# A change to a kernel

A Trainium2 kernel in raw Bass. Each change is traced through the code before it is run; then its result is given, and at the end why.

## The inputs

From the reference program:

~~~python
D_MODEL = 1024
BATCH = 1
SEQ = 256
DEPTH = 2
CHUNK = 64
Q_BLOCK = 128
EPS = 1e-6
N_A_LAYERS = DEPTH // 2
N_B_LAYERS = DEPTH - N_A_LAYERS
A_HEADS = 6
A_HEAD_DIM = 128
A_WIDTH = A_HEADS * A_HEAD_DIM
CONV_K = 4
B_HEADS = 6
QK_NOPE = 128
QK_ROPE = 64
V_HEAD = 128
Q_LORA = 256
KV_LORA = 256
B_WIDTH = B_HEADS * V_HEAD
ROPE_THETA = 10000.0
N_MEM = 256
MEM_HEADS = 4
MEM_HEAD_DIM = 64
MEM_WIDTH = MEM_HEADS * MEM_HEAD_DIM
D_FF = 2816
MIX_WIDTH = A_WIDTH + MEM_WIDTH
A_IN = 4 * A_WIDTH + 2 * A_HEADS + MEM_WIDTH
B_IN = Q_LORA + MEM_WIDTH
DEPTH_2 = 1
SSM_EXPAND = 2
SSM_D_INNER = SSM_EXPAND * D_MODEL
SSM_HEAD_DIM = 64
SSM_HEADS = SSM_D_INNER // SSM_HEAD_DIM
SSM_GROUPS = 8
SSM_HEADS_PER_GROUP = SSM_HEADS // SSM_GROUPS
SSM_STATE = 128
SSM_CONV = 4
SSM_CHUNK = 128
SSM_CONV_DIM = SSM_D_INNER + 2 * SSM_GROUPS * SSM_STATE
ATT_HEADS = 8
ATT_HEAD_DIM = 128
ATT_WIDTH = ATT_HEADS * ATT_HEAD_DIM
MOBA_BLOCK = 256
MOBA_TOPK = 3
N_BRANCHES = 2
LN_EPS = 1e-5
def setup_inputs(seed=0):
    out = dict(first_inputs(seed))
    for name, value in second_inputs(seed + 1).items():
        if name != "x":
            out[name + "_2"] = value
    for name, value in third_inputs(seed + 2).items():
        if name != "x":
            out[name + "_3"] = value
    return out
def setup_inputs(seed=0):
    import zlib
    import numpy as np
    out = dict(_drawn_inputs(seed))
    spreads = {}
    factors = {'mem_norm': 7.171,
     'b_q_norm': 6.995,
     'kv_in_norm': 4.39,
     'kv_lat_norm': 4.418,
     'ffn_norm_3': 6.903,
     'mix_norm_3': 22.776,
     'b_scale_3': 3.243}
    for name, (base, spread) in spreads.items():
        noise = np.random.default_rng([zlib.crc32(name.encode()), seed]).standard_normal(out[name].shape)
        drawn = base * np.exp(spread * noise) if base else spread * noise
        out[name] = __import__('jax').numpy.asarray(drawn.astype(out[name].dtype))
    for name, factor in factors.items():
        out[name] = (out[name] * factor).astype(out[name].dtype)
    return out
~~~

## The kernel

This version passes the check below. Parts that the changes do not touch are left out, as marked.

~~~python
from contextlib import ExitStack, contextmanager
import numpy as np
import concourse.bass as bass
from concourse import mybir
F32 = mybir.dt.float32
F32R = mybir.dt.float32r
I32 = mybir.dt.int32
ALU = mybir.AluOpType
ACT = mybir.ActivationFunctionType
AX_X = mybir.AxisListType.X
P = 128
D = 1024
T = 256
NT = T // P
DC = D // P
# ... lines 16 to 19 left out
SLOTS = 5
LEAD = 3
EPS, LN_EPS, RMS_EPS = 1e-6, 1e-5, 1e-5
ALPHA = 2.0 ** 0.25
CH = 64
NH = 6
DK = 128
MEM = 256
MH, MD = 4, 64
ROPE = 64
LAT = 256
GRP = 8
HPG = 4
SH = GRP * HPG
# ... lines 34 to 38 left out
CONSTS = {}
# ... lines 40 to 43 left out
    CONSTS[_name] = (_at, _at + _cols)
# ... lines 45 to 67 left out
    put("epsilon", np.tile(np.array([EPS, 1e-5]), (P, 1)))
# ... lines 69 to 72 left out
class Count:
    def __init__(self, sem):
        self.sem, self.base, self.sent = sem, 0, 0
    def __call__(self, n):
        return self.sem, self.base + n
    def up(self, by=1):
        self.sent += by
        return self.sem, by
class Core:
    def __init__(self, nc, ctx, A):
        self.nc, self.ctx, self.A = nc, ctx, A
        self.semaphores, self.named = {}, 0
        self.block = None
        self.wl = self.sb("weights_lo", [P, SLOTS, SLOT], F32R)
        self.raw = nc.alloc_sbuf_tensor_at("weights_raw", [P, SLOTS, SLOT], F32, offset=nc.sbuf_base - SLOTS * SLOT * 4)
        self.wh = self.sb("weights_hi", [P, SLOTS, SLOT], F32R)
        self.const = self.sb("const", [P, CONST_COLS])
        self.x = self.sb("x", [P, NT, D])
        self.h = self.sb("h", [P, DC, T])
        self.hi = self.sb("input_hi", [P, DC, T], F32R)
        self.lo = self.sb("input_lo", [P, DC, T], F32R)
        self.acc = ctx.enter_context(nc.psum_tensor("acc", [P, 4, 512], F32))
        self.work = ctx.enter_context(nc.psum_tensor("work", [P, 4, 512], F32))
        self.root, self.rstd = self.sb("root", [P, 2 * NT]), self.sb("inverse_root", [P, T + NT])
        self.half = self.sb("half_inverse_root", [P, NT])
# ... lines 98 to 100 left out
        self.rounded = ctx.enter_context(nc.semaphore("weights_rounded"))
        self.split = ctx.enter_context(nc.semaphore("weights_split"))
        self.used = ctx.enter_context(nc.semaphore("weights_used"))
        self.banks = self.count_of("output_bank_complete")
        self.quarters, self.added = self.lasting("quarters_complete"), self.lasting("residual_added")
        self.feeds = self.norms = self.row_feeds = 0
        self.turned, self.fed_hi, self.fed = (self.lasting("input_" + s) for s in ("turned", "rounded", "split"))
        self.squared, self.rooted, self.inverse, self.spread, self.summed, self.ready = (
            self.lasting("input_" + s) for s in ("squared", "rooted", "inverse", "diagonal", "row_summed", "row_ready"))
# ... lines 110 to 115 stand in the diff
    def lasting(self, name):
        return Count(self.ctx.enter_context(self.nc.semaphore(name)))
    def sb(self, name, shape, dt=F32):
        return self.ctx.enter_context(self.fresh(name, shape, dt))
    def fresh(self, name, shape, dt):
        self.named += 1
        return self.nc.sbuf_tensor(f"{name}_{self.named}", shape, dt)
    def c(self, name):
        a, b = CONSTS[name]
        return self.const[:, a:b]
    def count_of(self, name):
        if name not in self.semaphores:
            self.semaphores[name] = Count(self.ctx.enter_context(self.nc.semaphore(name)))
        return self.semaphores[name]
# ... lines 130 to 134 left out
    def stage(self, items=0, join=False):
        first = self.taken
# ... lines 137 to 148 left out
    def rows(self, w, r0, kc):
        self.items.append(([(slice(0, w.shape[1]), w[r0:r0 + kc * P, :].rearrange("(k p) n -> p k n", p=P))], kc, w.shape[1], None))
    def halves(self, gate, up, g0, u0, k0, gain):
        parts = [(slice(j * FSTEP, (j + 1) * FSTEP), w[k0 * P:(k0 + 4) * P, c0:c0 + FSTEP].rearrange("(k p) n -> p k n", p=P))
                 for j, (w, c0) in enumerate(((gate, g0), (up, u0)))]
        self.items.append((parts, 4, 2 * FSTEP, None if gain is None else (gain, k0)))
    def raw_item(self, n):
        _, kc, cols, _ = self.items[n]
        return self.raw[:, n % SLOTS, 0:kc * cols]
# ... lines 158 to 165 stand in the diff
            parts, kc, _, _ = self.items[n]
            landed = self.landed[n % SLOTS]
            for cols, src in parts:
                sp.dma_start(self.raw_item(n).rearrange("p (k n) -> p k n", k=kc)[:, :, cols], src).then_inc(*landed.up(16))
            self.landing.append(landed.sent)
            self.issued += 1
    def round_weights(self, act, upto):
        upto = min(upto, self.taken + LEAD)
        while self.n_rounded < min(len(self.items), upto):
# ... lines 175 to 177 left out
            act.wait_ge(self.landed[n % SLOTS].sem, self.landing[n])
            if gain is None:
                last = self.nc.scalar.activation(self.wh[:, n % SLOTS, 0:kc * cols], raw, ACT.Copy)
            else:
                g = self.g[gain[0]]
                for k in range(kc):
                    last = self.nc.scalar.activation(hi[:, k, :], raw[:, k * cols:(k + 1) * cols], ACT.Copy,
                                                     scale=g[:, gain[1] + k:gain[1] + k + 1])
            last.then_inc(self.rounded, 1)
            self.n_rounded += 1
    def split_weights(self, dve, upto):
        upto = min(upto, self.taken + LEAD)
        while self.n_split < min(len(self.items), upto):
            n = self.n_split
            _, kc, cols, gain = self.items[n]
            raw, hi, lo = self.raw_item(n), self.item(n)[0], self.item(n)[1]
            dve.wait_ge(self.rounded, n + 1)
# ... lines 195 to 203 left out
            last.then_inc(self.split, 1)
            self.n_split += 1
    def arrived(self, pe, n):
        pe.wait_ge(self.split, n + 1)
    def project(self, pe, n, out, pair, before=None):
        wh, wl = self.item(n)
        hi, lo = pair
# ... lines 211 to 213 left out
        if before is None:
            order = [(m, k) for m in range(parts) for k in range(kc)]
        else:
            order = [(m, k) for k0 in range(0, kc, 4) for m in range(parts) for k in range(k0, min(k0 + 4, kc))]
# ... lines 218 to 227 left out
    def accumulate(self, pe, n, pair, first, last_item):
        wh, wl = self.item(n)
        hi, lo = pair
        kc = wh.shape[1]
        self.arrived(pe, n)
        order = [(m, k) for m in range(DC) for k in range(kc)] if last_item else \
# ... lines 234 to 245 left out
        wh, wl = self.item(n)
        hi, lo = pair
# ... lines 248 to 258 left out
        wh, wl = self.item(n)
        hi, lo = pair
# ... lines 261 to 272 left out
        wh, wl = self.item(n)
        hi, lo = pair
        t, half = q
        kc, ts, cols = wh.shape[1], slice(t * P, (t + 1) * P), slice(half * 512, (half + 1) * 512)
# ... lines 277 to 284 left out
        order = tail.order
# ... lines 286 to 306 left out
        t, half = q
# ... lines 308 to 317 left out
BY_TOKENS = ((0, 0), (0, 1), (1, 0), (1, 1))
BY_HALVES = ((0, 0), (1, 0), (0, 1), (1, 1))
class Feed:
    def __init__(self, K, src, order, gain=None, norm=False, row=False):
        self.K, self.src, self.order, self.gain, self.norm, self.row = K, src, order, gain, norm, row
        self.turns_left = 4
    def begin(self, ready, late=False):
        K = self.K
        self.late = late
        self.ready = ready
        self.n, K.feeds = K.feeds, K.feeds + 1
# ... lines 329 to 336 left out
        K = self.K
        t, half = self.order[i]
# ... lines 339 to 343 left out
            last = K.nc.tensor.transpose(self.bank(i)[:, c * P:(c + 1) * P], self.src[:, t, at:at + P], K.c("ident"))
# ... lines 345 to 347 left out
        K, nc = self.K, self.K.nc
        t, half = self.order[i]
        act.wait_ge(*K.turned(4 * self.n + i + 1))
        ts = slice(t * P, (t + 1) * P)
# ... lines 352 to 361 left out
        K, nc = self.K, self.K.nc
        t, half = self.order[i]
        dve.wait_ge(*K.fed_hi(4 * self.n + i + 1))
        ts = slice(t * P, (t + 1) * P)
# ... lines 366 to 376 left out
        K, nc = self.K, self.K.nc
# ... lines 378 to 388 left out
        K, nc = self.K, self.K.nc
# ... lines 390 to 395 left out
            nc.vector.tensor_tensor(K.diag[:, :, :], K.c("ident").unsqueeze(1).to_broadcast([P, NT, P]),
                                    self.rcol.unsqueeze(2).to_broadcast([P, NT, P]), ALU.mult).then_inc(*K.spread.up())
# ... lines 398 to 403 left out
        K = self.K
# ... lines 405 to 408 left out
        K = self.K
# ... lines 410 to 433 left out
        self.K, self.feed, self.order = K, feed, feed.order
    def begin(self):
        K = self.K
        self.at, self.quarter_at = K.added.sent, K.quarters.sent
        at = self.at
        self.feed.begin(lambda i: K.added(at + i + 1))
# ... lines 440 to 444 left out
        K, feed = self.K, self.feed
# ... lines 446 to 453 left out
        K, feed = self.K, self.feed
# ... lines 455 to 465 left out
class NormTail:
    early = False
    order = BY_TOKENS
    def __init__(self, K, feed, gain, bias=None, first_tokens=False):
        self.K, self.feed, self.rows = K, feed, [v for v in (gain, bias) if v is not None]
# ... lines 471 to 473 left out
    def begin(self):
        K = self.K
        self.at, self.quarter_at = K.added.sent, K.quarters.sent
        self.normed_at, self.centred_at = K.normed.sent, K.centred.sent
        self.rooted, self.step = (K.count_of("residual_" + s) for s in ("rooted", "step"))
        if self.feed:
            self.feed.begin(lambda i: K.normed(self.normed_at + i + 1), late=True)
    def sync_part(self, sp):
        K = self.K
# ... lines 483 to 485 left out
        for i, row in enumerate(self.rows):
# ... lines 487 to 489 left out
        K, nc, feed = self.K, self.K.nc, self.feed
# ... lines 491 to 502 left out
    def vector_part(self, dve, last_item, alpha, scale_of):
        K, nc, feed = self.K, self.K.nc, self.feed
# ... lines 505 to 535 left out
        def split(t):
            if feed:
                feed.split_quarter(dve, 2 * t)
                feed.split_quarter(dve, 2 * t + 1)
# ... lines 540 to 554 left out
class Input:
    def __init__(self, K, src, chunks=DC, pair=None):
        self.K, self.src, self.chunks = K, src, chunks
        self.hi, self.lo = pair or (K.hi, K.lo)
        self.before = 0
        self.rounded, self.split = K.count_of("source_rounded"), K.count_of("source_split")
    def round_chunk(self, act, c):
        if c == 0:
            self.before = self.rounded.sent
        self.K.nc.scalar.activation(self.hi[:, c % DC, :], self.src[:, c, :], ACT.Copy).then_inc(*self.rounded.up())
    def split_chunk(self, dve, c):
        dve.wait_ge(*self.rounded(self.before + c + 1))
        self.K.nc.vector.tensor_tensor(self.lo[:, c % DC, :], self.src[:, c, :], self.hi[:, c % DC, :].bitcast(F32),
                                       ALU.subtract).then_inc(*self.split.up())
# ... lines 569 to 574 left out
    def before_chunk(self, pe, k):
        pe.wait_ge(*self.split(k + 1))
# ... lines 577 to 582 left out
def plan_ffn(K, gate, up, g0, u0, down, gain):
# ... lines 584 to 588 left out
    K.rows(down, (NF - 1) * FSTEP, 2)
def plan_rows(K, w):
    for r in range(0, w.shape[0], 2 * P):
        K.rows(w, r, 2)
# ... lines 593 to 604 stand in the diff
    groups = [([name], v.rearrange("(c p) -> c p", p=P)) for name, v in vectors]
    for names, v in ((["ffn1_0", "ffn1_1"], A["ffn1_norm"]), (["mix_0", "mix_1"], A["mix_norm"]),
                     (["ffn2_0", "ffn2_1"], A["ffn2_norm"]), (["mix3_0", "mix3_1"], A["mix_norm_3"]),
                     (["ffn3_00", "ffn3_01", "ffn3_10", "ffn3_11"], A["ffn_norm_3"].rearrange("a b d -> (a b) d")),
                     ([f"conv_a{k}" for k in range(4)], A["a_conv"][0]), ([f"conv_s{k}" for k in range(4)], A["conv_w_2"])):
        groups.append((names, v.rearrange("n (c p) -> (n c) p", p=P)))
    K.g, pieces, at = {}, [], 0
    for names, v in groups:
# ... lines 613 to 616 left out
        while done < n:
            k = min(n - done, P - (at + done) % P)
            pieces.append(((at + done) // P, (at + done) % P, k, v[done:done + k, :]))
# ... lines 620 to 690 stand in the diff
                                                ("squared", "summed", "rooted", "inverse", "normed"))
    sq = K.h if squares is None else squares
    with ExitStack() as e, K.stage() as (block, _):
        wide_root = e.enter_context(K.fresh("wide_root", [P, 2, T], F32))
        @block.sync
        def _(sp):
            K.load_weights(sp)
        @block.scalar
        def _(act):
            for c in range(0, chunks, 2):
                nc.scalar.activation(sq[:, c:c + 2, :], src[:, c:c + 2, :], ACT.Square).then_inc(*squared.up())
            act.wait_ge(*summed(1))
            nc.scalar.activation(wide_root[:, 0, :], K.acc[:, 0, 0:T], ACT.Sqrt, bias=K.c("epsilon")[:, 0:1],
                                 scale=1.0 / (chunks * P)).then_inc(*rooted.up())
        @block.tensor
        def _(pe):
            for c in range(chunks):
                pe.wait_ge(*squared(c // 2 + 1))
                last = nc.tensor.matmul(K.acc[:, 0, 0:T], K.c("ones"), sq[:, c, :], start=(c == 0), stop=(c == chunks - 1))
            last.then_inc(*summed.up())
        @block.vector
        def _(dve):
            dve.wait_ge(*rooted(1))
            nc.vector.reciprocal(wide_root[:, 1, :], wide_root[:, 0, :]).then_inc(*inverse.up())
            dve.wait_ge(*inverse(1))
            for c in range(chunks):
                nc.vector.scalar_tensor_tensor(out=dst[:, c, :], in0=src[:, c, :], scalar=gain[:, c:c + 1],
                                               in1=wide_root[:, 1, :], op0=ALU.mult, op1=ALU.mult).then_inc(*normed.up())
def ffn(K, feed, tail, alpha=1.0, join=True):
    nc, norm = K.nc, feed.norm
# ... lines 721 to 723 left out
    with ExitStack() as e:
# ... lines 725 to 728 left out
        with K.stage(3 * NF, join=join) as (block, n0):
# ... lines 730 to 735 left out
            two = lambda bank: bank.rearrange("p (m t) -> p m t", m=2)
            @block.sync
            def _(sp):
                tail.sync_part(sp)
                K.load_weights(sp)
            @block.tensor
            def _(pe):
                def part(bank, n, c0, w0, before=None):
                    wh, wl = K.item(n)
# ... lines 745 to 836 left out
def project_out(K, src, chunks, tail, alpha=1.0, inp=None):
    nc, passed = K.nc, inp
    inp = inp or Input(K, src, chunks=chunks)
    items = chunks // 2
    with ExitStack() as e, K.stage(items, join=passed is not None) as (block, n0):
# ... lines 842 to 845 left out
        def _(sp):
            if not passed:
                tail.sync_part(sp)
            K.load_weights(sp)
# ... lines 850 to 865 left out
        def _(act):
            inp.scalar_part(act)
            K.round_weights(act, n0 + LEAD)
            for i in range(items):
                K.round_weights(act, n0 + i + 1 + LEAD)
                for c in range(DC + 2 * i, min(DC + 2 * i + 2, chunks)):
                    act.wait_ge(K.used, n0 + i + 1)
                    inp.round_chunk(act, c)
            tail.scalar_part(act)
# ... lines 875 to 885 left out
def project_features(K, src, chunks, dst, pair=None):
    nc = K.nc
    added = K.count_of("output_added")
    inp = Input(K, src, chunks=chunks, pair=pair)
    items = chunks // 2
    with K.stage(items) as (block, n0):
        @block.sync
        def _(sp):
            K.load_weights(sp)
        @block.tensor
        def _(pe):
            for i in range(items):
                inp.before_chunk(pe, 2 * i + 1)
                c = 2 * i % DC
                K.accumulate(pe, n0 + i, (inp.hi[:, c:c + 2, :], inp.lo[:, c:c + 2, :]), i == 0, i == items - 1)
        @block.scalar
        def _(act):
            inp.scalar_part(act)
            K.round_weights(act, n0 + LEAD)
            for i in range(items):
                K.round_weights(act, n0 + i + 1 + LEAD)
                for c in range(DC + 2 * i, min(DC + 2 * i + 2, chunks)):
                    act.wait_ge(K.used, n0 + i + 1)
                    inp.round_chunk(act, c)
# ... lines 910 to 925 left out
    with K.stage(join=True) as (block, _):
        @block.sync
        def _(sp):
            for t in range(NT):
                sp.wait_ge(*K.normed(tail.normed_at + 2 * t + 2))
                sp.dma_start(out[0, t * P:(t + 1) * P, :], K.x[:, t, :]).then_inc(*stored.up(16))
            sp.wait_ge(*stored(16 * NT))
def project_jobs(K, jobs, inp=None, norm=False, scale=None, chunks_of=None, gated=None):
    nc = K.nc
    passed, scaled, multiplied = (K.count_of("projection_" + s) for s in ("passed_on", "scaled", "multiplied"))
    with ExitStack() as e:
        tmp = e.enter_context(K.fresh("projection", [P, 2, 2, T], F32)) if norm else None
        with K.stage(len(jobs), join=isinstance(inp, Feed)) as (block, n0):
# ... lines 939 to 941 left out
            def _(sp):
                K.load_weights(sp)
# ... lines 944 to 1006 left out
def project_tokens(K, dst_of, sizes, norm=False, func=ACT.Copy):
    nc = K.nc
    passed = K.count_of("projection_passed_on")
    with K.stage(len(sizes)) as (block, n0):
        @block.sync
        def _(sp):
            K.load_weights(sp)
# ... lines 1014 to 1039 left out
        def _(dve):
            K.split_weights(dve, n0 + len(sizes) + LEAD)
def project_conv(K, dst, taps, inp, norm=False, bias=None):
    nc = K.nc
    zeroed, raw, tap, silued = (K.count_of("conv_" + s) for s in ("zeroed", "raw_ready", "tap_added", "silued"))
    items = dst.shape[1] // 2
# ... lines 1046 to 1048 left out
        with K.stage(items, join=isinstance(inp, Feed)) as (block, n0):
            bank = lambda i: K.work[:, i % 4, :].rearrange("p (m t) -> p m t", m=2)
            @block.sync
            def _(sp):
                K.load_weights(sp)
            @block.tensor
            def _(pe):
                for i in range(items):
                    if i >= 4:
                        pe.wait_ge(*raw(i - 3))
                    K.project(pe, n0 + i, K.work[:, i % 4, :], (K.hi, K.lo),
                              (lambda k: inp.before_chunk(pe, k)) if inp and i == 0 else None)
                    if i == 0 and inp:
                        inp.sum_row(pe)
# ... lines 1063 to 1116 left out
def attend(K, heads, terms, v_of, out_of, scale, mask=None, width=P):
    nc = K.nc
    scored, scaled, maxed, negated, exped, inverse, normed, turned, turned_copied, mixed, copied = (
        K.count_of("attention_" + s) for s in ("scored", "scaled", "maxed", "negated", "exped", "inverse",
                                             "normed", "turned", "turned_copied", "mixed", "copied"))
# ... lines 1122 to 1126 left out
        rows = lambda h: slice(64 * (h % 2), 64 * (h % 2) + 64) if width == 64 else slice(0, P)
        with K.stage() as (block, _):
            @block.sync
            def _(sp):
                K.load_weights(sp)
# ... lines 1132 to 1219 left out
        def _(dve):
            for n, op in enumerate(ops):
                if n:
                    dve.wait_ge(*step(n))
                op().then_inc(*step.up())
def group_norm(K, src, groups, per, scale_width, eps, combine, scratch=None, squares=None):
    nc = K.nc
    squared, summed, rooted, inverse, spread, rowed, done = (K.count_of("group_norm_" + s) for s in (
        "squared", "summed", "rooted", "inverse", "diagonals", "rows_ready", "done"))
    pairs, columns = groups // 2, groups * NT
    with ExitStack() as e:
        sq = squares if squares is not None else e.enter_context(K.fresh("squares", [P, 2, 2 * per, T], F32))
        diag = scratch if scratch is not None else e.enter_context(K.fresh("diagonals", [P, 2, 2 * NT, P], F32))
        col = e.enter_context(K.fresh("norm_columns", [P, 2, columns], F32))
        bank = lambda g: K.work[:, g % 4, :].rearrange("p (a t) -> p a t", a=2)
        steps = len(combine(0, bank(0)))
        with K.stage() as (block, _):
            @block.sync
            def _(sp):
                K.load_weights(sp)
# ... lines 1240 to 1251 left out
            def _(pe):
                for g in range(pairs):
                    pe.wait_ge(*squared(g + 1))
                    for a in range(2):
                        for t in range(NT):
                            at = (2 * g + a) * NT + t
# ... lines 1258 to 1268 left out
            def _(dve):
# ... lines 1270 to 1280 left out
                for g in range(pairs):
# ... lines 1282 to 1284 left out
                    for op in combine(2 * g, bank(g)):
                        op().then_inc(*done.up())
                        dve.wait_ge(*done(done.sent))
def softplus(K, dst, z, e, u, l):
    nc = K.nc
    v, s = K.count_of("softplus_vector"), K.count_of("softplus_scalar")
    with K.stage() as (block, _):
        @block.vector
        def _(dve):
# ... lines 1294 to 1296 left out
            nc.vector.tensor_tensor(e, e, l, ALU.subtract).then_inc(*v.up())
# ... lines 1298 to 1301 left out
            nc.vector.tensor_copy(dst, l).then_inc(*v.up())
            dve.wait_ge(*v(5))
            nc.vector.tensor_tensor(z, e, z, ALU.subtract).then_inc(*v.up())
            dve.wait_ge(*s(2))
            nc.vector.tensor_tensor(dst, dst, l, ALU.add).then_inc(*v.up())
            dve.wait_ge(*v(7))
            nc.vector.reciprocal(e, u).then_inc(*v.up())
# ... lines 1309 to 1311 left out
            nc.vector.tensor_tensor(dst, dst, z, ALU.add).then_inc(*v.up())
        @block.scalar
        def _(act):
            act.wait_ge(*v(3))
            nc.scalar.activation(e, e, ACT.Exp).then_inc(*s.up())
            act.wait_ge(*v(6))
            nc.scalar.activation(l, u, ACT.Ln).then_inc(*s.up())
def delta_mixer(K, inp):
    nc, A = K.nc, K.A
    N = NH * NT
    with ExitStack() as e:
        def sb(name, shape):
            return e.enter_context(K.fresh(name, shape, F32))
        qkv = sb("qkv", [P, 3 * NH, T])
        gate = sb("gate", [P, NH, T])
        qm = sb("q_mem", [P, 2, T])
# ... lines 1328 to 1335 stand in the diff
        vtok = sb("v_tokens", [P, N, P])
        small = sb("delta_small", [P, 16, N])
        al = sb("a_log_bias", [P, 2, NH])
# ... lines 1339 to 1353 left out
        def row(col):
            return col.unsqueeze(2).to_broadcast([P, N, P])
        turned, copied = K.count_of("transposed"), K.count_of("copied")
        small_turned, small_copied = K.count_of("small_transposed"), K.count_of("small_copied")
        loaded, gated = K.count_of("inputs_loaded"), K.count_of("gates_ready")
        with K.stage() as (block, _):
            @block.sync
            def _(sp):
                sp.dma_start(al[:, 0, :], A["a_A_log"][0:1, :].to_broadcast([P, NH])).then_inc(*loaded.up(16))
                sp.dma_start(al[:, 1, :], A["a_dt_bias"][0:1, :].to_broadcast([P, NH])).then_inc(*loaded.up(16))
                K.load_weights(sp)
            @block.tensor
            def _(pe):
# ... lines 1367 to 1370 left out
                for b in range(6):
                    if b >= 4:
                        pe.wait_ge(*copied(b - 3))
                    for j in range(4):
                        hh, t = 2 * (b % 3) + j // 2, j % 2
                        src = qkv[:, (NH if b < 3 else 2 * NH) + hh, t * P:(t + 1) * P]
                        last = nc.tensor.transpose(K.work[:, b % 4, j * P:(j + 1) * P], src, K.c("ident"))
                    last.then_inc(*turned.up())
            @block.vector
            def _(dve):
# ... lines 1381 to 1388 left out
                for b in range(6):
                    dst = (ktok if b < 3 else vtok)[:, 4 * (b % 3):4 * (b % 3) + 4, :]
# ... lines 1391 to 1393 left out
            def _(act):
                act.wait_ge(*loaded(32))
                act.wait_ge(*small_copied(1))
                nc.scalar.activation(h_t(beta), ba[:, :, 0:NH].rearrange("p t h -> p h t"), ACT.Sigmoid)
                nc.scalar.activation(al[:, 0, :], al[:, 0, :], ACT.Exp).then_inc(*gated.up())
# ... lines 1399 to 1493 left out
            def _(sp):
                K.load_weights(sp)
# ... lines 1496 to 1551 left out
            def _(act):
                for q in range(G, STEPS):
                    act.wait_ge(*first(q + 1))
                    if q >= 2 * G:
                        act.wait_ge(*second(q - 2 * G + 1))
                    nc.scalar.activation(Y[:, parts(q), :].rearrange("p n i -> p (n i)"), first_bank(q), ACT.Copy)\
                        .then_inc(*taken.up())
# ... lines 1559 to 1561 left out
            def _(dve):
                v = vec
                nc.vector.tensor_tensor(kb[:, :, :], ktok[:, :, :], row(kbs), ALU.mult).then_inc(*v.up())
                nc.vector.tensor_tensor(ktok[:, :, :], ktok[:, :, :], row(ekd), ALU.mult).then_inc(*v.up())
                nc.vector.tensor_tensor(qT, qT, heads(E[:, :, :]), ALU.mult).then_inc(*v.up())
                dve.wait_ge(*prod(1))
                nc.vector.tensor_copy(U[:, :, :].rearrange("p n i -> p (n i)"), K.acc[:, 0:3, :].rearrange("p b i -> p (b i)"))\
                    .then_inc(*v.up())
# ... lines 1570 to 1581 left out
            def _(act):
                act.wait_ge(*prod(2))
                nc.scalar.activation(WT[:, :, :].rearrange("p n i -> p (n i)"), K.work[:, 0:3, :].rearrange("p b i -> p (b i)"),
                                     ACT.Copy).then_inc(*exps.up())
# ... lines 1586 to 1667 left out
        def _(pe):
            for j in range(m):
                last = nc.tensor.matmul(K.acc[0:ROPE, j // 2, (j % 2) * T:(j % 2 + 1) * T], K.c("swap")[0:ROPE, :],
                                        x[:, j, :], start=True, stop=True)
            last.then_inc(*swapped.up())
        @block.vector
        def _(dve):
            dve.wait_ge(*swapped(1))
            s3 = K.acc[0:ROPE, :, :].rearrange("p b i -> p (b i)")[:, 0:m * T].rearrange("p (m t) -> p m t", m=m)
            nc.vector.tensor_tensor(tmp, s3, sin.unsqueeze(1).to_broadcast([ROPE, m, T]), ALU.mult).then_inc(*step.up())
            nc.vector.tensor_tensor(x, x, cos.unsqueeze(1).to_broadcast([ROPE, m, T]), ALU.mult).then_inc(*step.up())
            dve.wait_ge(*step(2))
            nc.vector.tensor_tensor(x, x, tmp, ALU.add).then_inc(*step.up())
# ... lines 1681 to 1692 left out
            def _(sp):
                sp.dma_start(pos[:, :], A["positions"][0:1, :].to_broadcast([ROPE, T])).then_inc(*loaded.up(16))
                K.load_weights(sp)
# ... lines 1696 to 1719 left out
            def _(act):
                act.wait_ge(*v(9))
                nc.scalar.activation(sin, ang[:, :], ACT.Sin).then_inc(*s.up())
                nc.scalar.activation(cos, ang[:, :], ACT.Sin, scale=0.5).then_inc(*s.up())
# ... lines 1724 to 1739 left out
            def _(sp):
                K.load_weights(sp)
# ... lines 1742 to 1766 left out
            def _(dve):
                inp.vector_part(dve)
                K.split_weights(dve, n0 + LEAD)
                K.split_weights(dve, n0 + NH // 2 + LEAD)
# ... lines 1771 to 1797 left out
            def _(sp):
                K.load_weights(sp)
# ... lines 1800 to 1820 left out
            def _(dve):
                inp.vector_part(dve)
                K.split_weights(dve, n0 + LEAD)
                K.split_weights(dve, n0 + 2 + LEAD)
# ... lines 1825 to 1844 left out
def hybrid_attention(K, feed, dtT):
    nc, bg = K.nc, K.g["b_gate"]
    with ExitStack() as e:
# ... lines 1848 to 1857 left out
        with K.stage(21, join=True) as (block, n0):
            VI, QI, GI, DI, OI = n0, n0 + 4, n0 + 12, n0 + 16, n0 + 17
            work = lambda i: K.work[:, i % 4, :].rearrange("p (m t) -> p m t", m=2)
            @block.sync
            def _(sp):
                K.load_weights(sp)
# ... lines 1864 to 2092 left out
                def silu(i):
                    act.wait_ge(*tap(6 * i + 6))
                    c = 2 * pair_of(i)
                    nc.scalar.activation(xbc[:, c:c + 2, :], summed_taps[:, i % 2, :, :], ACT.Silu).then_inc(*silued.up())
# ... lines 2097 to 2206 left out
def hybrid_gates(K, xbc, xlo, before, tail):
# ... lines 2208 to 2212 left out
    with ExitStack() as e:
# ... lines 2214 to 2218 left out
        with K.stage(20, join=True) as (block, n0):
            lo_done, mixed_done = lo_ready(0)[1], mixed(0)[1]
            GI, OI = n0 + 8, n0 + 12
            pairs = lambda v, b: v[:, 2 * b:2 * b + 2, :].rearrange("p c t -> p (c t)")
            @block.sync
            def _(sp):
                sp.wait_ge(*before)
                tail.sync_part(sp)
                K.load_weights(sp)
# ... lines 2228 to 2531 left out
def gating_mixer(K, x_in, tail):
    nc, A = K.nc, K.A
    with ExitStack() as e:
# ... lines 2535 to 2545 left out
        with K.stage() as (block, _):
            @block.sync
            def _(sp):
                sp.dma_start(ws[:, :, :], A["a_w_s_3"][0].rearrange("h t s -> t h s")).then_inc(*loaded.up(16))
                sp.dma_start(bs[:, :, :].rearrange("p h t -> p (h t)"),
                             A["a_b_s_3"].rearrange("a h t -> a (h t)").to_broadcast([P, GH * P])).then_inc(*loaded.up(16))
                K.load_weights(sp)
# ... lines 2553 to 2571 left out
            def _(act):
# ... lines 2573 to 2577 left out
                nc.scalar.activation(col[:, 1, :], col[:, 0, :], ACT.Sqrt, bias=K.c("epsilon")[:, 0:1],
                                     scale=1.0 / (2 * D)).then_inc(*rooted.up())
            @block.vector
            def _(dve):
# ... lines 2582 to 2592 left out
                dve.wait_ge(*loaded(32))
# ... lines 2594 to 2608 left out
def pool_mixer(K, x_in, tail):
    nc, A = K.nc, K.A
    PAD = 16
    with ExitStack() as e:
# ... lines 2613 to 2617 left out
            def _(dve):
                for m in (a, b, c):
                    nc.vector.memset(m[:, :, 0:PAD], 0.0).then_inc(*ready.up())
# ... lines 2621 to 2623 left out
        ops, src = [], a
        for n, dst in enumerate((b, c, b, c)):
            ops.append(lambda n=n, dst=dst, src=src: nc.vector.tensor_tensor(
                dst[:, 2 * n:, PAD:], src[:, 2 * n:, PAD:], src[:, 2 * n:, PAD - 2 ** n:PAD + T - 2 ** n], ALU.add))
            src = dst
# ... lines 2629 to 2632 left out
        for n, m in enumerate((b, c, b, c)):
            ops.append(lambda n=n, m=m: nc.vector.scalar_tensor_tensor(
                out=pooled[:, 2 * n:2 * n + 2, :], in0=m[:, 2 * n:2 * n + 2, PAD:], scalar=1.0 / WINDOWS[n],
                in1=a[:, 2 * n:2 * n + 2, PAD:], op0=ALU.mult, op1=ALU.subtract))
        vector_chain(K, ops)
# ... lines 2638 to 2657 stand in the diff
        AW = NH * DK
# ... lines 2659 to 2664 stand in the diff
        for i in range(NH // 2):
            K.columns(A["w_ukv"], 4 * P * i, 4 * P, 2)
        plan_ffn(K, gu[1], gu[1], 0, FF, dn[1], "ffn1_1")
        plan_columns(K, A["b_w_in"][0], 0, LAT + MH * MD, "mix_1")
# ... lines 2669 to 2697 left out
        plan_rows(K, A["b_w_out_3"][0])
        plan_ffn(K, f3[1, 1], f3[1, 1], 0, FF, o3[1, 1], "ffn3_11")
        def next_ffn(order=BY_HALVES):
# ... lines 2701 to 2714 stand in the diff
        project_out(K, K.h, DC, FeedTail(K, second))
        latent = mixer(None)
        ffn(K, second, FeedTail(K, latent))
        with ExitStack() as e:
# ... lines 2719 to 2734 left out
        first = next_ffn(BY_TOKENS)
        ffn(K, plain[2], NormTail(K, first, A["ln3_g_2"], A["ln3_b_2"]), alpha=ALPHA)
        for layer in range(2):
            mix, second = mixer(K.g[f"mix3_{layer}"]), next_ffn()
            ffn(K, first, FeedTail(K, mix))
            first = next_ffn()
# ... lines 2741 to 2765 left out
~~~

## The check

Each version is built for the chip and then run in the instruction-level simulator with its race detector on. The run must end, and the outputs must be finite and agree with the reference within bounds. A version can fail by a data race, a semaphore race, a deadlock, NaN or inf, wrong values, a read of memory that it has not written, or a refusal by the build. The simulator fills memory that was never written with NaN and refuses most reads of bytes that still belong to an earlier tile. The race detector takes semaphore waits and drains, with what follows from them, as order. Queue order serves between TensorE's matmuls and transposes, except in the row-tile case below; on another engine it does not order a compute instruction's write after an earlier compute instruction's read, whatever the distance. It also counts as data races, when nothing orders them, two engines on one PSUM bank and 32-partition quadrant, reads included; two matmuls from different row tiles of one tiling mode into one bank and quadrant; and two Pool instructions in which different Q7 cores both read or both write the same 16 partitions, the cores being counted from each operand's start partition. A wait on an engine's compute instruction covers its earlier compute instructions. Most reads of SBUF or PSUM bytes last written under another tensor's name are refused, padding included.

## Change 1, to the kernel above

~~~diff
--- before.py
+++ after.py
@@ -110,6 +110,7 @@
         self.halved = self.lasting("input_inverse_halved")
         self.normed, self.rows_loaded, self.centred, self.scaled = (
             self.lasting(s) for s in ("residual_normed", "gain_rows_loaded", "residual_centred", "residual_scaled"))
+        self.constants_loaded = self.lasting("constants_loaded")
         self.items, self.landing = [], []
         self.issued = self.n_rounded = self.n_split = 0
         self.taken = 0
@@ -158,8 +159,8 @@
     def item(self, n):
         _, kc, cols, _ = self.items[n]
         return [w[:, n % SLOTS, 0:kc * cols].rearrange("p (k n) -> p k n", k=kc) for w in (self.wh, self.wl)]
-    def load_weights(self, sp):
-        while self.issued < min(len(self.items), self.taken + SLOTS):
+    def load_weights(self, sp, upto=None):
+        while self.issued < min(len(self.items), self.taken + SLOTS if upto is None else upto):
             n = self.issued
             if n >= SLOTS:
                 sp.wait_ge(self.used, n - SLOTS + 1)
@@ -593,12 +594,11 @@
 def plan_columns(K, w, c0, n, gain=None):
     for c in range(c0, c0 + n, FSTEP):
         K.columns(w, c, min(FSTEP, c0 + n - c), w.shape[0] // P, gain)
-def load_inputs(K):
+def start(K, feed):
     nc, A = K.nc, K.A
     rows = K.ctx2.enter_context(K.fresh("vector_rows", [P, 4, P], F32))
     cleared, turned, copied = (K.count_of(s) for s in ("rows_cleared", "transposed", "copied"))
-    first_constants, vectors_loaded = K.count_of("identity_loaded"), K.count_of("vectors_loaded")
-    K.arrays_loaded = [K.lasting(f"{name}_loaded") for name in ("mem", "x")]
+    first_constants, vectors_loaded, x_loaded = (K.count_of(s) for s in ("identity_loaded", "vectors_loaded", "x_loaded"))
     vectors = [("mem_norm", A["mem_norm"]), ("kv_in", A["kv_in_norm"]), ("kvlat", A["kv_lat_norm"]), ("bq", A["b_q_norm"][0]),
                ("aout", A["a_out_norm"][0]), ("conv_b", A["conv_b_2"]), ("ssm_norm", A["ssm_norm_w_2"]),
                ("b_gate", A["b_gate_2"]), ("v_gain", A["a_v_norm_3"][0]), ("pool_scale", A["b_scale_3"][0])]
@@ -620,71 +620,49 @@
             done += k
         at += n
     assert at <= 4 * P
-    def load_rows(queue, part):
-        for tile, p, k, src in part:
-            queue.dma_start(rows[p:p + k, tile, :], src).then_inc(*vectors_loaded.up(16))
-    with K.stage() as (block, _):
+    split_at = CONSTS["tri64"][0]
+    with K.stage(join=True) as (block, _):
+        feed.begin(lambda i: x_loaded(16 * (feed.order[i][0] + 1)))
         @block.gpsimd
         def _(pool):
             nc.gpsimd.memset(rows[:, :, :], 0.0).then_inc(*cleared.up())
         @block.sync
         def _(sp):
-            sp.dma_start(K.const[:, 0:CONSTS["tri64"][0]], A["consts"][:, 0:CONSTS["tri64"][0]])\
-                .then_inc(*first_constants.up(16))
-            for n, (name, dst) in enumerate((("mem", K.mem_tokens), ("x", K.x))):
-                sp.dma_start(dst[:, :, :], A[name][0].rearrange("(t p) d -> p t d", p=P)).then_inc(*K.arrays_loaded[n].up(16))
-            sp.wait_ge(*cleared(1))
-            load_rows(sp, pieces[1::2])
+            sp.dma_start(K.const[:, 0:split_at], A["consts"][:, 0:split_at]).then_inc(*first_constants.up(16))
+            for t in range(NT):
+                sp.dma_start(K.x[:, t, :], A["x"][0, t * P:(t + 1) * P, :]).then_inc(*x_loaded.up(16))
             K.load_weights(sp)
+            sp.dma_start(K.const[:, split_at:], A["consts"][:, split_at:]).then_inc(*K.constants_loaded.up(16))
         @block.scalar
         def _(act):
             act.wait_ge(*cleared(1))
-            load_rows(act, pieces[0::2])
+            for tile, p, k, src in pieces:
+                act.dma_start(rows[p:p + k, tile, :], src).then_inc(*vectors_loaded.up(16))
+            for i in range(4):
+                feed.round_quarter(act, i)
+            act.wait_ge(*copied(1))
+            K.round_weights(act, 2)
+            feed.square_rows(act)
             K.round_weights(act, LEAD)
         @block.tensor
         def _(pe):
             pe.wait_ge(*first_constants(16))
+            for i in range(4):
+                feed.turn(pe, i)
             pe.wait_ge(*vectors_loaded(16 * len(pieces)))
             for tile in range(4):
                 last = nc.tensor.transpose(K.acc[:, 0, tile * P:(tile + 1) * P], rows[:, tile, :], K.c("ident"))
             last.then_inc(*turned.up())
         @block.vector
         def _(dve):
+            for i in range(4):
+                feed.split_quarter(dve, i)
             dve.wait_ge(*turned(1))
             nc.vector.tensor_copy(K.params[:, :], K.acc[:, 0, :]).then_inc(*copied.up())
+            dve.wait_ge(*copied(1))
+            K.split_weights(dve, 2)
+            feed.invert_root(dve)
             K.split_weights(dve, LEAD)
-def load_constants(K):
-    loaded, start = K.count_of("constants_loaded"), CONSTS["tri64"][0]
-    with K.stage() as (block, _):
-        @block.sync
-        def _(sp):
-            sp.dma_start(K.const[:, start:], K.A["consts"][:, start:]).then_inc(*loaded.up(16))
-def await_constants(K):
-    loaded = K.count_of("constants_loaded")
-    with K.stage() as (block, _):
-        @block.sync
-        def _(sp):
-            sp.wait_ge(*loaded(0))
-def feed_now(K, feed, loaded):
-    feed.begin(lambda i: loaded(16))
-    with K.stage() as (block, _):
-        @block.sync
-        def _(sp):
-            K.load_weights(sp)
-        @block.tensor
-        def _(pe):
-            for i in range(4):
-                feed.turn(pe, i)
-        @block.scalar
-        def _(act):
-            for i in range(4):
-                feed.round_quarter(act, i)
-            feed.square_rows(act)
-        @block.vector
-        def _(dve):
-            for i in range(4):
-                feed.split_quarter(dve, i)
-            feed.invert_root(dve)
 def rms_norm(K, src, dst, gain, chunks=DC, squares=None):
     nc = K.nc
     squared, summed, rooted, inverse, normed = (K.count_of("norm_" + s) for s in
@@ -1328,8 +1306,7 @@
         baT = sb("beta_a_features", [2 * NH, 1, T])
         ba = sb("beta_a_raw", [P, NT, 2 * NH])
         project_conv(K, qkv, [K.g[f"conv_a{k}"] for k in range(4)], inp, norm=True)
-        project_jobs(K, [(gate[:, 2 * i:2 * i + 2, :], ACT.Silu, None) for i in range(3)] +
-                     [(baT[:, :, :], ACT.Copy, None), (qm[:, :, :], ACT.Copy, None)], norm=True)
+        gates_and_memory(K, gate, baT, qm)
         inner = e.enter_context(ExitStack())
         sb = lambda name, shape: inner.enter_context(K.fresh(name, shape, F32))
         ktok = sb("k_tokens", [P, N, P])
@@ -2638,20 +2615,134 @@
         project_jobs(K, [(K.h[:, 2 * i:2 * i + 2, :], ACT.Copy, None) for i in range(4)], inp=Input(K, pooled),
                      scale=K.g["pool_scale"], chunks_of=lambda i: slice(2 * i, 2 * i + 2))
         project_out(K, K.h, DC, tail)
-def memory_keys(K):
-    feed = Feed(K, K.mem_tokens, BY_HALVES, K.g["mem_norm"], norm=True, row=True)
-    feed_now(K, feed, K.arrays_loaded[0])
-    project_jobs(K, [(K.mem_k[:, layer, :, :], ACT.Copy, None) for layer in range(2)], norm=True, inp=feed)
-    project_tokens(K, lambda layer, t: K.mem_v[:, layer, t, :], [T, T], norm=True)
+def gates_and_memory(K, gate, baT, qm):
+    nc, A = K.nc, K.A
+    with ExitStack() as e:
+        sb = lambda name, shape, dt=F32: e.enter_context(K.fresh(name, shape, dt))
+        tmp, mem, col = sb("projection", [P, 2, 2, T]), sb("mem_tokens", [P, NT, D]), sb("mem_columns", [P, 3, NT])
+        mhi, mlo = sb("mem_hi", [P, DC, T], F32R), sb("mem_lo", [P, DC, T], F32R)
+        loaded, scaled, passed, turned = (K.count_of(s) for s in (
+            "inputs_loaded", "projection_scaled", "projection_passed_on", "transposed"))
+        squared, rooted, inverse, normed = (K.count_of("norm_" + s) for s in ("squared", "rooted", "inverse", "normed"))
+        rounded, split = K.count_of("source_rounded"), K.count_of("source_split")
+        with K.stage(9) as (block, n0):
+            KI, VI = n0 + 5, n0 + 7
+            two = lambda bank: bank.rearrange("p (m t) -> p m t", m=2)
+            row = lambda rows, m: K.rstd[0:rows, 0:T].unsqueeze(1).to_broadcast([rows, m, T])
+            @block.sync
+            def _(sp):
+                sp.dma_start(mem[:, :, :], A["mem"][0].rearrange("(t p) d -> p t d", p=P)).then_inc(*loaded.up(16))
+                K.load_weights(sp)
+                sp.wait_ge(*K.constants_loaded(K.constants_loaded.sent))
+            @block.tensor
+            def _(pe):
+                for i in range(5):
+                    if i == 4:
+                        pe.wait_ge(*scaled(1))
+                    K.project(pe, n0 + i, K.work[:, i % 4, :], (K.hi, K.lo))
+                    if i == 2:
+                        for j in range(4):
+                            t, half = j // 2, j % 2
+                            pe.wait_ge(*normed(t + 1))
+                            for c in range(4):
+                                at = half * 512 + c * P
+                                last = nc.tensor.transpose(K.acc[:, j, c * P:(c + 1) * P], mem[:, t, at:at + P], K.c("ident"))
+                            last.then_inc(*turned.up())
+                pe.wait_ge(*split(4))
+                for layer in range(2):
+                    pe.wait_ge(*scaled(2 + layer))
+                    K.project(pe, KI + layer, K.work[:, 1 + layer, :], (mhi, mlo))
+                for layer in range(2):
+                    wh, wl = K.item(VI + layer)
+                    K.arrived(pe, VI + layer)
+                    pe.wait_ge(*scaled(4 + layer))
+                    for t in range(NT):
+                        o, ts = K.work[:, (3 + layer) % 4, t * T:(t + 1) * T], slice(t * P, (t + 1) * P)
+                        for c in range(DC):
+                            nc.tensor.matmul(o, mhi[:, c, ts], wh[:, c], start=(c == 0), stop=False)
+                            nc.tensor.matmul(o, mhi[:, c, ts], wl[:, c], start=False, stop=False)
+                            last = nc.tensor.matmul(o, mlo[:, c, ts], wh[:, c], start=False, stop=(c == DC - 1))
+                    last.then_inc(K.used, 1)
+            @block.scalar
+            def _(act):
+                def silu(i):
+                    act.wait_ge(*scaled(i + 1))
+                    nc.scalar.activation(gate[:, 2 * i:2 * i + 2, :], tmp[:, i % 2, :, :], ACT.Silu).then_inc(*passed.up())
+                K.round_weights(act, n0 + 1 + LEAD)
+                silu(0)
+                for t in range(NT):
+                    act.wait_ge(*loaded(16))
+                    nc.scalar.activation(mlo[:, 4 * t:4 * t + 4, :].rearrange("p c i -> p (c i)"), mem[:, t, :], ACT.Square,
+                                         accum_out=col[:, 0, t:t + 1]).then_inc(*squared.up())
+                act.wait_ge(*squared(NT))
+                nc.scalar.activation(col[:, 1, :], col[:, 0, :], ACT.Sqrt, bias=K.c("epsilon")[:, 0:1], scale=1.0 / D)\
+                    .then_inc(*rooted.up())
+                for i in (1, 2):
+                    K.round_weights(act, n0 + i + 1 + LEAD)
+                    silu(i)
+                for j in range(4):
+                    t, half = j // 2, j % 2
+                    act.wait_ge(*turned(j + 1))
+                    for c in range(4):
+                        at = 4 * half + c
+                        last = nc.scalar.activation(mhi[:, at, t * P:(t + 1) * P], K.acc[:, j, c * P:(c + 1) * P], ACT.Copy,
+                                                    scale=K.g["mem_norm"][:, at:at + 1])
+                    last.then_inc(*rounded.up())
+                    if j == 0:
+                        K.round_weights(act, n0 + 4 + LEAD)
+                K.round_weights(act, n0 + 5 + LEAD)
+                for layer in range(2):
+                    K.round_weights(act, KI + layer + 1 + LEAD)
+                    act.wait_ge(K.used, KI + layer + 1)
+                    nc.scalar.activation(K.mem_k[:, layer, :, :], two(K.work[:, 1 + layer, :]), ACT.Copy)
+                for layer in range(2):
+                    K.round_weights(act, VI + layer + 1 + LEAD)
+                    act.wait_ge(K.used, VI + layer + 1)
+                    nc.scalar.activation(K.mem_v[:, layer, :, :], two(K.work[:, (3 + layer) % 4, :]), ACT.Copy)
+            @block.vector
+            def _(dve):
+                def scale(i):
+                    dve.wait_ge(K.used, n0 + i + 1)
+                    if i >= 2 and i < 3:
+                        dve.wait_ge(*passed(i - 1))
+                    bank = K.work[:, i % 4, :]
+                    if i < 3:
+                        ins = nc.vector.tensor_tensor(tmp[:, i % 2, :, :], two(bank), row(P, 2), ALU.mult)
+                    elif i == 3:
+                        ins = nc.vector.tensor_tensor(baT[:, :, :], bank[0:2 * NH, 0:T].unsqueeze(1), row(2 * NH, 1), ALU.mult)
+                    else:
+                        ins = nc.vector.tensor_tensor(qm[:, :, :], two(bank), row(P, 2), ALU.mult)
+                    ins.then_inc(*scaled.up())
+                K.split_weights(dve, n0 + 1 + LEAD)
+                scale(0)
+                dve.wait_ge(*rooted(1))
+                nc.vector.reciprocal(col[:, 2, :], col[:, 1, :]).then_inc(*inverse.up())
+                dve.wait_ge(*inverse(1))
+                for t in range(NT):
+                    nc.vector.tensor_scalar(mem[:, t, :], mem[:, t, :], col[:, 2, t:t + 1], None, ALU.mult).then_inc(*normed.up())
+                for i in (1, 2, 3):
+                    K.split_weights(dve, n0 + i + 1 + LEAD)
+                    scale(i)
+                for j in range(4):
+                    t, half = j // 2, j % 2
+                    dve.wait_ge(*rounded(j + 1))
+                    for c in range(4):
+                        at = 4 * half + c
+                        last = nc.vector.scalar_tensor_tensor(
+                            out=mlo[:, at, t * P:(t + 1) * P], in0=K.acc[:, j, c * P:(c + 1) * P],
+                            scalar=K.g["mem_norm"][:, at:at + 1], in1=mhi[:, at, t * P:(t + 1) * P].bitcast(F32),
+                            op0=ALU.mult, op1=ALU.subtract)
+                    last.then_inc(*split.up())
+                K.split_weights(dve, n0 + 5 + LEAD)
+                scale(4)
+                for i in range(4):
+                    K.split_weights(dve, KI + i + 1 + LEAD)
 def build(nc, A, out):
     with ExitStack() as ctx:
         K = Core(nc, ctx, A)
         memory = ctx.enter_context(ExitStack())
         K.mem_k = memory.enter_context(K.fresh("mem_keys", [P, 2, 2, MEM], F32))
         K.mem_v = memory.enter_context(K.fresh("mem_values", [P, 2, NT, MH * MD], F32))
-        for c in (0, MH * MD):
-            for layer in range(2):
-                plan_columns(K, A["w_mem_kv"][layer], c, MH * MD)
         gu, dn = A["ffn1_w_gu"], A["ffn1_w_down"]
         gu2, dn2 = A["ffn2_w_gu"], A["ffn2_w_down"]
         plan_ffn(K, gu[0], gu[0], 0, FF, dn[0], "ffn1_0")
@@ -2659,6 +2750,9 @@
         plan_columns(K, A["a_w_in"][0], 0, 4 * AW)
         plan_columns(K, A["a_w_in"][0], 4 * AW, 2 * NH)
         plan_columns(K, A["a_w_in"][0], 4 * AW + 2 * NH, MH * MD)
+        for c in (0, MH * MD):
+            for layer in range(2):
+                plan_columns(K, A["w_mem_kv"][layer], c, MH * MD)
         plan_rows(K, A["w_out"][0])
         plan_ffn(K, gu2[0], gu2[0], 0, FF, dn2[0], "ffn2_0")
         plan_columns(K, A["w_dkv"], 0, LAT + ROPE, "kv_in")
@@ -2701,14 +2795,9 @@
             return Feed(K, K.x, order, norm=True, row=True)
         def mixer(gain):
             return Feed(K, K.x, BY_HALVES, gain, norm=True, row=True)
+        first = next_ffn(BY_TOKENS)
         with ExitStack() as K.ctx2:
-            K.mem_tokens = K.ctx2.enter_context(K.fresh("mem_tokens", [P, NT, D], F32))
-            load_inputs(K)
-            load_constants(K)
-            memory_keys(K)
-            await_constants(K)
-            first = next_ffn()
-            feed_now(K, first, K.arrays_loaded[1])
+            start(K, first)
         mix, second = mixer(K.g["mix_0"]), next_ffn()
         ffn(K, first, FeedTail(K, mix), join=True)
         delta_mixer(K, mix)
~~~

### Trace

1. Hunks in order.
   - Core gains a lasting semaphore `constants_loaded`.
   - `load_weights` gains `upto`, which no printed call passes.
   - `start` replaces `load_inputs`, `load_constants`, `await_constants` and `feed_now`. It touches `rows`, `K.x`, `K.const`, `K.params`, acc bank 0, the feed's banks, `x_loaded`, `vectors_loaded` and `copied`.
   - `delta_mixer` calls `gates_and_memory`. This touches work banks 0-3, acc banks 0-3, `tmp`, `mem`, `mhi`, `mlo`, `col`, `mem_k` and `mem_v`.
   - The memory weight items move behind the `a_w_in` items.
   - `build` begins `first` in BY_TOKENS order and calls `start`.

2. Item order. `a_w_in` gives 3072/256 = 12 items: 9 for `project_conv` (18/2) and 3 gates. Then come one item of 12 columns and one of 256, followed by four memory items with c=0 before c=256. The stage takes 9: jobs n0..n0+4, keys n0+5 and n0+6, values n0+7 and n0+8. `KI = n0 + 5, VI = n0 + 7` agrees.

3. Work banks. Jobs 0-3 use banks 0-3, and job 4 reuses bank 0 after `scaled(1)`. Keys use banks 1 and 2 after `scaled(2)` and `scaled(3)`. Values use bank 3 after `scaled(4)` and bank 0 after `scaled(5)`. Each wait names the DVE read of that same bank. The two value groups per bank run one after the other, so the second `start` clears bits of a finished group only. This closes.

4. Acc banks in the same stage. PE fills bank j and raises `turned`. ACT reads after `turned(j + 1)`, and DVE reads after `rounded(j + 1)`. No two engines meet on one bank.

5. Could the weight pipeline deadlock?
   - Loading item n needs `used` ≥ n-4.
   - ACT rounds through n0+3, then n0+4 and n0+5 around the silus. It rounds n0+6 inside j=0 of the memory quarters.
   - DVE at i=3 splits through n0+6, so it needs that round. ACT reaches it once `turned(1)` arrives, which needs project 2 and `normed(1)`. DVE issued `normed` before i=1.
   - PE then runs project 3, DVE finishes scale(3) and the four splits, and PE's `split(4)` is met.
   - The last rounded item is n0+11, which needs `used` ≥ n0+7, the keys. ACT waits for both keys before its final rounding.
   - No cycle appears.

6. Memory data. `mlo` is first scratch for Square, 4*256 = 1024 elements, matching D. `rooted(1)` orders those writes and the reads of `mem` before DVE scales `mem` in place. `mhi` and `mlo` are written over all 8 chunks and both token halves before PE reads them. `tmp[:, 0]` is rewritten at i=2 after `passed(1)`. `two(...)` of a value bank gives [P, 2, 256], the shape of `mem_v[:, layer]`. All close.

7. Constants. The second part of `const` is issued on SP in `start`, and `K.constants_loaded(16)` is awaited in the gates stage. The old memory feed and projections ran before `await_constants`, so ident, ones and epsilon lie in the first part. The one increment of 16 has one waiter with the full value. Nothing printed before that wait reads the later columns.

8. `rows` is freed when `K.ctx2` closes, yet the next ffn joins. Its DMA writes precede PE through `vectors_loaded(16 * len(pieces))`, which is a total count. PE's reads precede `turned(1)` and so `copied`. ACT and DVE both waited on that chain before any ffn work, so reuse of those 2048 bytes by them is ordered.

9. Do PE's row transposes into acc bank 0 meet a feed quarter? `self.bank(i)` is in left-out lines, so this cannot be decided from the print. Stage's handling of `join=True` on the first block is also left out.

10. `x_loaded` is one semaphore, raised by two DMAs:
   `for t in range(NT): sp.dma_start(K.x[:, t, :], ...).then_inc(*x_loaded.up(16))`.
   SP puts no wait between t=0 and t=1, so both are in flight together and the semaphore ends at 32. The feed's readiness is `lambda i: x_loaded(16 * (feed.order[i][0] + 1))`. `first = next_ffn(BY_TOKENS)` has order (0,0), (0,1), (1,0), (1,1), so quarters 0 and 1 wait for 16, and quarters 2 and 3 wait for 32.

11. Does 16 mean that `K.x[:, 0, :]` has landed? The Trainium skill's DMA page says each participating engine posts its own +1. It adds that two DMAs in flight on one semaphore can fill each other's count, and that completion is not FIFO per issuing queue. With 128 partitions each copy runs on 16 engines. Twelve increments from t=0 and four from t=1 make 16 while part of tile 0 is stale. A whole-DMA view gives the same answer, since t=1 may finish first and supply the 16. The wait of quarters 0 and 1 can therefore be met by different increments.

12. Does something else order it? PE's only other earlier wait is `first_constants(16)`, a different DMA. ACT's `cleared(1)` concerns `rows`. The following `K.load_weights(sp)` uses per-slot semaphores. Nothing separates the two x copies.

13. Is the pattern used elsewhere in waited form? `stored(16 * NT)`, `loaded(32)` and `vectors_loaded(16 * len(pieces))` all await the total. `landed` is per slot, and its two-part items record the final `landed.sent`. The removed code used a separate semaphore per array with a single DMA each. The new intermediate wait of 16 out of 32 is thus a different pattern, and the suspicion stands.

14. Weighing. The gates stage holds up in banks, counts and pipeline. Space there cannot be totalled because SLOT and the constants' width are left out. The fault met first is the wait on `x_loaded` for 16 with two unordered DMAs of 16 outstanding, in the first block. It is a semaphore race on its face, and the possible stale read of `K.x[:, 0, :]` follows from it. The forecast is that the race detector reports the semaphore.

Verdict before the run: it fails with a semaphore race (chance of passing: 13 in 100).

### Result

The version failed with a semaphore race.

~~~text
SemaphoreRace: PE (I-128) waits for semaphore $131 x_loaded >= 16, which can be met by SP (I-57) (incremented it to 16) and also by SP (I-58) (incremented it to 32): on hardware the wait may pass after either.
~~~

## Trying a fix

Steps 10 to 12 found this fault. PE I-128 is a feed wait for `x_loaded` >= 16; SP I-57 and I-58 are the two copies into `K.x`, which raise it to 16 and 32. Each token tile needs its own semaphore, which also preserves the early start.

~~~diff
--- before.py
+++ after.py
@@ -599,5 +599,6 @@
     rows = K.ctx2.enter_context(K.fresh("vector_rows", [P, 4, P], F32))
     cleared, turned, copied = (K.count_of(s) for s in ("rows_cleared", "transposed", "copied"))
-    first_constants, vectors_loaded, x_loaded = (K.count_of(s) for s in ("identity_loaded", "vectors_loaded", "x_loaded"))
+    first_constants, vectors_loaded = (K.count_of(s) for s in ("identity_loaded", "vectors_loaded"))
+    x_loaded = [K.lasting(f"x_{t}_loaded") for t in range(NT)]
     vectors = [("mem_norm", A["mem_norm"]), ("kv_in", A["kv_in_norm"]), ("kvlat", A["kv_lat_norm"]), ("bq", A["b_q_norm"][0]),
                ("aout", A["a_out_norm"][0]), ("conv_b", A["conv_b_2"]), ("ssm_norm", A["ssm_norm_w_2"]),
@@ -623,5 +624,5 @@
     split_at = CONSTS["tri64"][0]
     with K.stage(join=True) as (block, _):
-        feed.begin(lambda i: x_loaded(16 * (feed.order[i][0] + 1)))
+        feed.begin(lambda i: x_loaded[feed.order[i][0]](16))
         @block.gpsimd
         def _(pool):
@@ -631,5 +632,5 @@
             sp.dma_start(K.const[:, 0:split_at], A["consts"][:, 0:split_at]).then_inc(*first_constants.up(16))
             for t in range(NT):
-                sp.dma_start(K.x[:, t, :], A["x"][0, t * P:(t + 1) * P, :]).then_inc(*x_loaded.up(16))
+                sp.dma_start(K.x[:, t, :], A["x"][0, t * P:(t + 1) * P, :]).then_inc(*x_loaded[t].up(16))
             K.load_weights(sp)
             sp.dma_start(K.const[:, split_at:], A["consts"][:, split_at:]).then_inc(*K.constants_loaded.up(16))
~~~

Each semaphore now has one DMA of 16 and every wait on it asks for 16, so no other copy can meet the wait. Quarters 0 and 1 name tile 0, quarters 2 and 3 name tile 1. One more semaphore is needed, a small risk. The larger risk is a fault the first hid: the bank of `self.bank(i)` against the row transposes into acc bank 0. Chance of passing: 80 in 100.

The patched version passed the check.

The run confirms that the message is gone and that the feed's bank, the larger risk the forecast named, does not fail in the simulator; no chip ran it. The patch cures the fault, adds no order beyond each tile's own load, and keeps the early start. It costs one more semaphore. That the feed's waits all go through the readiness function rests on left-out lines. The printed code shows no other place to mend.

## Why change 1 failed

Where several DMAs in flight raise one semaphore, a wait for part of its total does not say which of them supplied the count. Such a wait is safe only when the increment it does not count is ordered after the wait, or after the increments it does count; here SP issues both copies with no wait between them, so neither holds. The check's message applies this rule, and the Trainium skill's DMA page gives the ground: engines finish independently, and two DMAs in flight on one semaphore can fill each other's count. Before the change `K.x` came in one DMA on its own semaphore, so `loaded(16)` was its full total.

A chip can be harmed: increments from the second copy can complete the 16 while part of `K.x[:, 0, :]` is still stale, and the transposes would then read it. The skill page reports such stale partitions on trn2 for this pattern; this kernel's case there is not run.

The trace in hindsight. The forecast was right, and steps 10 to 12 decided it. Step 11 goes too far in its whole-DMA view, that t=1 may finish first and supply all 16. Both copies run on the same 16 engines, and each engine's increment for t=1 is a strongly ordered write that lands after that engine's earlier writes for t=0. What a chip can do is mix the counts, as the same step's twelve and four show. Steps 7 and 9 rested on left-out lines; the patched version settles their doubts for the simulator.

To carry over. When one load is cut into several DMAs so that consumers can start early, check what else can raise the semaphore of each partial wait. Give each piece its own semaphore, or wait for the full total, or order the later DMA after the wait or after the earlier DMA's completion.
